# A change to a kernel

A Trainium2 kernel in raw Bass. Each change is traced through the code before it is run; then its result is given, and at the end why.

## The inputs

From the reference program:

~~~python
D_MODEL = 2048
BATCH = 1
SEQ = 256
DEPTH = 1
CHUNK = 64
MIX_WIDTH = D_MODEL
GLA_HEADS = 4
GLA_DV = MIX_WIDTH // 2 // GLA_HEADS
GLA_DK = GLA_DV // 2
GLA_GATE_RANK = 16
GLA_TAU = 16.0
RET_HEADS = 4
RET_DV = MIX_WIDTH // 2 // RET_HEADS
RET_DK = RET_DV
ROPE_BASE = 10000.0
PEER_HEADS = 8
PEER_NKEYS = 128
PEER_N = PEER_NKEYS * PEER_NKEYS
PEER_QDIM = 256
PEER_TOPK = 16
PEER_TOKEN_BLOCK = 128
LN_EPS = 1e-5
DEEPNORM_ALPHA = (2 * DEPTH) ** 0.25
DEEPNORM_BETA = (8 * DEPTH) ** -0.25
PROJ_SIZES = (GLA_HEADS * GLA_DK, GLA_HEADS * GLA_DK, GLA_HEADS * GLA_DV, GLA_HEADS * GLA_DV, GLA_GATE_RANK,
              RET_HEADS * RET_DK, RET_HEADS * RET_DK, RET_HEADS * RET_DV, RET_HEADS * RET_DV)
PROJ_COLS = sum(PROJ_SIZES)
VALUE_SLOTS = (2, 7)
kernel_name = "hybrid_gla_retention_peer_block"
_drawn_inputs = setup_inputs
def setup_inputs(seed: int = 0) -> dict:
    key = jax.random.key(seed)
    ks = jax.random.split(key, 16)
    f32 = jnp.float32
    def nrm(k, shape, scale):
        return jax.random.normal(k, shape, f32) * scale
    col_scale = jnp.concatenate([jnp.full((n,), DEEPNORM_BETA if i in VALUE_SLOTS else 1.0, f32)
                                 for i, n in enumerate(PROJ_SIZES)])
    return {
        "x": nrm(ks[0], (BATCH, SEQ, D_MODEL), 1.0),
        "w_in": nrm(ks[1], (DEPTH, D_MODEL, PROJ_COLS), D_MODEL ** -0.5) * col_scale,
        "w_gla_gate_up": nrm(ks[2], (DEPTH, GLA_GATE_RANK, GLA_HEADS * GLA_DK), GLA_GATE_RANK ** -0.5),
        "b_gla_gate": nrm(ks[3], (DEPTH, GLA_HEADS * GLA_DK), 0.1),
        "gla_norm_g": 1.0 + nrm(ks[4], (DEPTH, GLA_HEADS * GLA_DV), 0.02),
        "ret_norm_g": 1.0 + nrm(ks[5], (DEPTH, RET_HEADS * RET_DV), 0.02),
        "w_out": nrm(ks[6], (DEPTH, MIX_WIDTH, D_MODEL), MIX_WIDTH ** -0.5 * DEEPNORM_BETA),
        "ln1_g": 1.0 + nrm(ks[7], (DEPTH, D_MODEL), 0.02),
        "ln1_b": nrm(ks[8], (DEPTH, D_MODEL), 0.02),
        "w_peer_q": nrm(ks[9], (DEPTH, D_MODEL, PEER_HEADS * PEER_QDIM), D_MODEL ** -0.5),
        "peer_subkeys": nrm(ks[10], (DEPTH, PEER_HEADS, 2, PEER_NKEYS, PEER_QDIM // 2), (PEER_QDIM // 2) ** -0.5),
        "peer_u": nrm(ks[11], (DEPTH, PEER_N, D_MODEL), D_MODEL ** -0.5),
        "peer_v": nrm(ks[12], (DEPTH, PEER_N, D_MODEL), DEEPNORM_BETA),
        "ln2_g": 1.0 + nrm(ks[13], (DEPTH, D_MODEL), 0.02),
        "ln2_b": nrm(ks[14], (DEPTH, D_MODEL), 0.02),
    }
def setup_inputs(seed=0):
    import zlib
    import numpy as np
    out = dict(_drawn_inputs(seed))
    spreads = {}
    factors = {'gla_norm_g': 3.24, 'ret_norm_g': 3.302, 'ln2_g': 2.781, 'ln2_b': 2.788}
    for name, (base, spread) in spreads.items():
        noise = np.random.default_rng([zlib.crc32(name.encode()), seed]).standard_normal(out[name].shape)
        drawn = base * np.exp(spread * noise) if base else spread * noise
        out[name] = jnp.asarray(drawn.astype(out[name].dtype))
    for name, factor in factors.items():
        out[name] = (out[name] * factor).astype(out[name].dtype)
    return out
~~~

## The kernel

This version passes the check below. Parts that the changes do not touch are left out, as marked.

~~~python
import numpy as np
from contextlib import ExitStack
import concourse.bass as bass
from concourse import mybir
F32 = mybir.dt.float32
F32R = mybir.dt.float32r
U32 = mybir.dt.uint32
ALU = mybir.AluOpType
ACT = mybir.ActivationFunctionType
AX = mybir.AxisListType
P = 128
T, D = 256, 2048
TT, KT = T // P, D // P
# ... lines 14 to 16 left out
RH, RDK, RDV = 4, 256, 256
RANK = 16
PH, NK, TOPK = 8, 128, 16
COL = 512
EPS = 1e-5
ALPHA = 2 ** 0.25
LOW = -3.0e38
GQ, GV, GLR = 0, 1024, 3072
RQ, RV = GLR + RANK, GLR + RANK + 2048
U_PICK, U_TURN, U_SPREAD = 25, 51, 64
FAR = 768
# ... lines 28 to 33 stand in the diff
U_UNROLL = 72
U_TWO = 48
A_END, V_END, B_END, O_END, Q_END = 6, 10, 14, 18, 22
STEPS = 8
VRING = 8
LEAD = 3
RING, HI_RING = 8, 4
LEVELS = 6
LOG_GAMMA = np.log(1.0 - 2.0 ** (-5.0 - np.arange(RH, dtype=np.float32))).astype(np.float32)
KEEP = {"ident": P, "iota": P}
MIX = {"cos": T, "sin": T, "scan": T, "masks": (LEVELS + 1) * P, "decay": 3 * RH * P}
def constants():
    c = {}
    c["ident"] = np.eye(P, dtype=np.float32)
# ... lines 48 to 57 left out
    scale = np.float32(RDK ** -0.5)
    tiles = lambda g: [np.where(m // CH <= n // CH, np.exp(g * np.abs(m - n).astype(np.float32)), 0) * scale] * 2 + \
        [np.exp(g * (P + n - m).astype(np.float32)) * scale]
# ... lines 61 to 65 left out
def build(nc, x, w_in, w_up, b_gate, gla_g, ret_g, w_out, ln1_g, ln1_b, w_q, subkeys, peer_u, peer_v,
          ln2_g, ln2_b, keep_c, mix_c, out):
    ctx = ExitStack()
    with ctx:
        sem = lambda name: ctx.enter_context(nc.semaphore(name))
        base = -(-nc.sbuf_base // 64) * 64
        K = 1024
        def at(name, off, shape, dt=F32):
            return nc.alloc_sbuf_tensor_at(name, shape, dt, offset=base + off)
        BIG, HT, WRK, CST = 0, 128 * K, 160 * K, 200 * K
        act_w = at("act_w", BIG, [P, 2, T // 4, P // 2, 4])
        xT = at("xT", HT, [P, 2, KT, T], F32R)
        xT_hi, xT_lo = xT[:, 0], xT[:, 1]
        raw = at("raw", BIG, [P, RING, 2 * COL])
        w_lo = at("w_lo", BIG, [P, RING, 2 * COL], F32R)
        w_hi = at("w_hi", BIG + 32 * K, [P, HI_RING, 2 * COL], F32R)
# ... lines 82 to 84 left out
        x_sb = at("x_sb", WRK + 13 * K, [P, TT, D])
        o_sb = at("o_sb", WRK + 13 * K, [P, TT, D])
        gains = at("gains", BIG + 96 * K, [P, D])
        glr_raw = at("glr_raw", BIG + 80 * K, [P, KT, P])
        glr_both = at("glr_both", BIG + 64 * K, [P, KT, P], F32R)
        glr_x = at("glr_x", CST, [P, T])
        wup = at("wup", WRK + 37 * K, [P, GH * GDK])
        small = at("small", CST + 6656, [P, 200])
# ... lines 93 to 102 left out
        ln_rows = at("ln_rows", CST + 5632, [P, 2, KT])
        ln1g_sb, ln1b_sb = at("ln1g_sb", BIG + 48 * K, [P, D]), at("ln1b_sb", BIG + 56 * K, [P, D])
        x_again = at("x_again", BIG + 112 * K, [P, TT, D])
        h1_rows = at("h1_rows", BIG + 112 * K, [P, TT, D])
        n_perm = at("n_perm", BIG + 80 * K, [P, TT, D])
# ... lines 108 to 132 left out
        HALF = D // 2
# ... lines 134 to 142 left out
        h1_again = at("h1_again", BIG + 16 * K, [P, TT, D])
        sp_at = at("sp_at", CST + 4608, [P, 2, P], U32)
        sp_gate = at("sp_gate", CST + 5632, [P, P])
        sp_w = at("sp_w", CST + 6144, [P, P])
        sp_rows = at("sp_rows", HT + 16 * K, [P, S_SLOTS, FAR])
        far_sum = at("far_sum", WRK + 32 * K, [P, FAR])
        ln2g_sb = at("ln2g_sb", WRK + 32 * K, [P, D])
        ln2b_sb = at("ln2b_sb", BIG, [P, D])
        h1_dram = nc.dram_tensor("h1_dram", [T, D], F32, kind="Internal").ap()
# ... lines 152 to 161 left out
                    return tensor[:, off:off + n]
                off += n
        ident = cols(keepc, KEEP, "ident")
        iota = cols(keepc, KEEP, "iota")
        mc = lambda name: cols(mixc, MIX, name)
        bias4 = small[:, 0:4]
        stat6 = small[:, 8:8 + 96].rearrange("p (n s) -> p n s", s=6)
        mv = small[:, 104:136].rearrange("p (n s) -> p n s", s=2)
        rstd = small[:, 136:152]
        power = small[:, 152:168]
        var16 = small[:, 168:184]
# ... lines 173 to 178 stand in the diff
        glrT = at("glrT", CST + 4608, [P, T])
        ps = ctx.enter_context(nc.psum_tensor("ps", [P, 8, 512], F32))
        def bank(i, n=1):
            return ps[:, i:i + n, :].rearrange("p a b -> p (a b)")
        lvl_x = bank(6, 2)
        iota_ps = bank(6)[:, 0:P]
        pick = bank(2, 2).rearrange("p (n a) -> p n a", a=TOPK)
        def tile_w(half, il):
            return act_w[:, half, :, bass.ds(il, 1), :].rearrange("p q o t -> p q (o t)")
        def by_four(row):
            return row.rearrange("p (q t) -> p q t", t=4)
        def u_bank(i):
            return bank((0, 1, 7)[i % 3])
        def slot(j, f):
            return (4 * j + f) % UR
        keep_in, mix_in, glrw_in, wup_in = sem("keep_in"), sem("mix_in"), sem("glrw_in"), sem("wup_in")
        wup_zero, glr_half = sem("wup_zero"), sem("glr_half")
        x_in = [sem(f"x_in{i}") for i in range(4)]
        x_half, raw_half, hi_half, lo_half = sem("x_half"), sem("raw_half"), sem("hi_half"), sem("lo_half")
# ... lines 198 to 203 stand in the diff
        far_sb, lvl_free, o_mm, o_norm = sem("far_sb"), sem("lvl_free"), sem("o_mm"), sem("o_norm")
        rot_done, rs_mm, ra_done, ro_mm, ro_norm = (sem(n) for n in ("rot_done", "rs_mm", "ra_done", "ro_mm", "ro_norm"))
        sig_done, stat_done, rstd_done, gains_in = (sem(n) for n in ("sig_done", "stat_done", "rstd_done", "gains_in"))
        x2_in, ln1_in, y_half, h1_out, h1_in, h1_made = (sem(n) for n in ("x2_in", "ln1_in", "y_half", "h1_out", "h1_in", "h1_made"))
        ln1_rows_in = sem("ln1_rows_in")
        n_block = sem("n_block")
        busy_rows = sem("busy_rows")
        sk_in, sk_mm, sk_sb, score_mm, score_sb = (sem(n) for n in ("sk_in", "sk_mm", "sk_sb", "score_mm", "score_sb"))
        soft_d, soft_e, ijg_done, ijg_mm, ijg_sb = (sem(n) for n in ("soft_d", "soft_e", "ijg_done", "ijg_mm", "ijg_sb"))
        u_in = [sem(f"u_in{s}") for s in range(3)]
        ut_done, uhi_done, ulo_done, uparts_free, gelu_done, gelu_free = (
            sem(n) for n in ("ut_done", "uhi_done", "ulo_done", "uparts_free", "gelu_done", "gelu_free"))
        cross_done, u_sum = sem("cross_done"), sem("u_sum")
        iota_done, ones_done, hot_done, spread_mm, spread_free = sem("iota_done"), sem("ones_done"), sem("hot_done"), sem("spread_mm"), sem("spread_free")
        v_in = [sem(f"v_in{i}") for i in range(4)]
        v_hi_done, m_hi_done, v_lo_done, v_free, sum_done = sem("v_hi_done"), sem("m_hi_done"), sem("v_lo_done"), sem("v_free"), sem("sum_done")
        tok_in, picks_done, picks_out, picks_in, gate_in = (sem(n) for n in ("tok_in", "picks_done", "picks_out", "picks_in", "gate_in"))
        near_out, far_done = sem("near_out"), sem("far_done")
        far_out = [sem(f"far_out{s}") for s in range(2)]
        act_in = [sem(f"act_in{s}") for s in range(2)]
        row_in = [sem(f"row_in{s}") for s in range(S_SLOTS)]
        row_added, far_added = sem("row_added"), sem("far_added")
        last_in, y_done, y_pool, out_done = sem("last_in"), sem("y_done"), sem("y_pool"), sem("out_done")
        v_late, late_hi, late_lo, bank_read, gain_ps, shift_ps, shift_done, n_done = (sem(n) for n in ("v_late", "late_hi", "late_lo", "bank_read", "gain_ps", "shift_ps", "shift_done", "n_done"))
        ln_stat, ln_rstd = sem("ln_stat"), sem("ln_rstd")
        win = w_in[0]
        w_rows = lambda w, k: w[2 * k * P:2 * (k + 1) * P, :].rearrange("(k p) n -> p k n", p=P)
        wq_rows = w_q[0].rearrange("(q f l) n -> q l f n", q=4, f=KT)
        u_rows = peer_u[0].rearrange("(i b l) (q d) -> i q l b d", b=4, l=32, q=4)
        v_rows = peer_v[0].rearrange("(i j) d -> i j d", j=P)
        def raw_count(g):
            return 16 * (g + 1) if not isinstance(g, int) or g < O_END else 16 * O_END + 64 * (g + 1 - O_END)
        def used(g, k=STEPS - 1):
            return RING + STEPS * g + k + 1
# ... lines 238 to 241 left out
        def _(sp):
            def load_step(g, k, w, col):
                sp.wait_ge(step_free, STEPS * g + k + 1)
                sp.dma_start(raw[:, k, :].rearrange("p (k n) -> p k n", k=2), w_rows(w, k)[:, :, bass.ds(col, COL)]).then_inc(raw_in[k], 16)
            def load(g, w, col):
                for k in range(STEPS):
                    load_step(g, k, w, col)
            sp.sem_inc(step_free, RING)
# ... lines 250 to 263 left out
            with nc.allow_non_contiguous_dma(reason="512 bias values, one channel a partition"):
# ... lines 265 to 271 left out
            for g in range(A_END, B_END):
                half, first = divmod(g - A_END, 4)
                load(g, win, (GV if first < 2 else RV) + 2 * COL * half + COL * (first % 2))
                if g == V_END + 1:
                    sp.wait_ge(ro_mm, RH)
                    sp.dma_start(x_again[:], x[0].rearrange("(a p) d -> p a d", p=P)).then_inc(x2_in, 16)
                    with nc.allow_non_contiguous_dma(reason="2 x 2048 values, one channel a partition"):
                        for n, w in enumerate((ln1_g, ln1_b)):
                            for q in range(4):
                                sp.dma_start(ln_rows[32 * q:32 * q + 32, n, :], w[0].rearrange("(q f l) -> q l f", q=4, f=KT)[q]).then_inc(ln1_in, 16)
                if g == A_END + 2:
                    sp.wait_ge(lvl_acc, LEVELS)
                    sp.dma_start(gains[:, 0:D // 2], gla_g[0:1, :].to_broadcast([P, D // 2])).then_inc(gains_in, 16)
                    sp.dma_start(gains[:, D // 2:], ret_g[0:1, :].to_broadcast([P, D // 2])).then_inc(gains_in, 16)
            with sp.Fori(B_END, O_END - 1) as g:
                load(g, w_out[0], (g - B_END) * COL)
            half_row = lambda h: slice(h * HALF, (h + 1) * HALF)
            for k in range(STEPS):
                load_step(O_END - 1, k, w_out[0], (O_END - 1 - B_END) * COL)
                if k % 2:
                    dst, row, c = (ln1g_sb, ln1_g, half_row(k // 2)) if k < 4 else (ln1b_sb, ln1_b, half_row(k // 2 - 2))
# ... lines 293 to 295 left out
            for g in range(O_END, Q_END):
                col = (g - O_END) * COL
                for k in range(STEPS):
                    sp.wait_ge(step_free, STEPS * g + k + 1)
# ... lines 300 to 302 left out
                if g == O_END + 1:
                    sp.wait_ge(h1_made, TT)
                    sp.dma_start(h1_dram.rearrange("(a p) d -> p a d", p=P), h1_rows[:]).then_inc(h1_out, 16)
            sp.wait_ge(h1_out, 16)
            sp.wait_ge(tr_lo, 24)
# ... lines 308 to 335 left out
            sp.sem_inc(v_free, VRING)
            def load_v(i, s, freed=None):
                for h in range(2):
                    if freed is not None:
# ... lines 340 to 373 left out
            def store(a, b, done, n):
                c = slice(b * COL, (b + 1) * COL)
# ... lines 376 to 382 left out
            store(0, 3, y_pool, 2)
            store(1, 2, y_done, 5)
            store(1, 3, y_pool, 3)
            sp.wait_ge(out_done, 16 * TT * 4)
        def act_turn(act, use, c):
            act.wait_ge(tr_done, use * 8 + c + 1)
            act.activation(xT_hi[:, 2 * c:2 * c + 2, :].rearrange("p a b -> p (a b)"), bank(4 + c % 4), ACT.Copy).then_inc(tr_hi, 1)
        def act_scaled_turn(act, c):
            act.wait_ge(tr_done, 16 + c + 1)
            for k in range(2):
                z, kt = bank(4 + c % 4)[:, k * T:(k + 1) * T], 2 * c + k
# ... lines 394 to 399 stand in the diff
                for k in ks:
                    act.wait_ge(raw_in[k], raw_count(g))
                    act.wait_ge(step_free, used(g, k - HI_RING))
                    act.activation(w_hi[:, k % HI_RING, :], raw[:, k, :], ACT.Copy).then_inc(hi_done, 1)
            def evac_n(g, dst, tile):
                act.wait_ge(step_free, used(g))
                act.activation(dst[:, tile:tile + 4, :], bank(2 * (g % 2), 2).rearrange("p (a b) -> p a b", a=4), ACT.Copy).then_inc(acc_free, 1)
            def evac_t(g):
                act.wait_ge(step_free, used(g))
                act.activation(proj_v[:, :, (g - A_END) * COL:(g - A_END + 1) * COL], ps[:, 2 * (g % 2):2 * (g % 2) + 2, :], ACT.Copy).then_inc(acc_free, 1)
            def gate(g):
                act.wait_ge(step_free, used(g))
                if g > V_END:
                    act.wait_ge(acc_free, freed(g + 1))
                act.activation(sig[:], ps[:, 2 * (g % 2):2 * (g % 2) + 2, :], ACT.Sigmoid).then_inc(sig_done, 1)
            def level_exp(l):
# ... lines 416 to 420 left out
                act.activation(lvl_x, lvl_e[:].rearrange("p h t -> p (h t)"), ACT.Exp, scale=-1.0).then_inc(lvl_exp, 1)
            def later_turns(g, use, lead=LEAD):
                for k in range(4, STEPS):
                    hi_steps(g, (k,))
                    act_turn(act, use, k - 4 + lead)
                for c in range(4 + lead, 8):
# ... lines 427 to 429 left out
            act.activation(w_hi[:, 0, 0:COL], raw[:, 0, 0:COL], ACT.Copy).then_inc(hi_half, 1)
            act_turn(act, 0, 0)
            act.wait_ge(raw_in[0], 16)
            act.activation(w_hi[:, 0, COL:2 * COL], raw[:, 0, COL:2 * COL], ACT.Copy).then_inc(hi_done, 1)
# ... lines 434 to 438 left out
            later_turns(0, 0, lead=3)
# ... lines 440 to 449 left out
            for h in range(GH):
                act.activation(lvl_e[:, h, :], bank(5, 2)[:, h * T:(h + 1) * T], ACT.Abs, bias=bias4[:, h:h + 1])
            act.drain()
            hi_steps(1, (7,))
            act.activation(lvl_q[:], lvl_e[:], ACT.Exp, scale=-1.0)
            act.drain()
            act.activation(lvl_k[:], lvl_q[:], ACT.Ln, bias=1.0).then_inc(logsig_act, 1)
# ... lines 457 to 464 left out
            hi_steps(3, range(STEPS))
# ... lines 466 to 471 left out
            for g in range(A_END + 1, B_END):
                hi_steps(g, range(4))
                evac_t(g - 1) if g <= V_END else gate(g - 1)
                hi_steps(g, range(4, STEPS))
            for c in range(3):
                act_turn(act, 1, c)
                hi_steps(B_END, (c,))
            act_turn(act, 1, 3)
            gate(B_END - 1)
            for c in range(4, 8):
                hi_steps(B_END, (c - 1,))
                act_turn(act, 1, c)
            hi_steps(B_END, (7,))
            for g in range(B_END + 1, O_END):
                hi_steps(g, range(STEPS))
            hi_steps(O_END, range(4))
            for c in range(4):
# ... lines 489 to 495 stand in the diff
                act_scaled_turn(act, k)
            def evac_scores(n):
                if n == 0:
                    act.wait_ge(h1_made, TT)
                act.wait_ge(score_mm, n + 1)
                act.activation(scores[:, :, 4 * n:4 * n + 4, :].rearrange("p a r k -> p a (r k)"), ps[:, 4 + 2 * (n % 2):6 + 2 * (n % 2), :], ACT.Copy).then_inc(score_sb, 1)
            for g in range(O_END + 1, Q_END):
                hi_steps(g, (0,))
                if g > O_END + 1:
                    evac_scores(g - O_END - 2)
                hi_steps(g, (1, 2, 3))
                evac_n(g - 1, qT, 4 * (g - 1 - O_END))
                hi_steps(g, range(4, STEPS))
# ... lines 509 to 529 left out
            def ones(n):
                act.activation(act_w[:, 1, 4 * n:4 * n + 4].rearrange("p q (a i) t -> p (q a) (i t)", i=P // 4), iota.unsqueeze(1).to_broadcast([P, 8, P]),
                               ACT.Copy, bias=1.0, scale=0.0).then_inc(ones_done, 1)
            u_high(0, 0, range(4))
            u_high(0, 1, (0, 1))
            evac_n(Q_END - 1, qT, 4 * (Q_END - 1 - O_END))
# ... lines 536 to 626 left out
            def last_scaled(a, b, n):
                act.wait_ge(shift_done, n)
                act.activation(h1_again[:, a, b * COL:(b + 1) * COL], h1_again[:, a, b * COL:(b + 1) * COL], ACT.Identity,
                               bias=shift[:, a:a + 1], scale=rstd[:, a:a + 1]).then_inc(n_done, 1)
# ... lines 631 to 643 left out
        def norm_apply(dve, o, gain, shift, a, done):
            dve.scalar_tensor_tensor(o, o, mv[:, a, 0:1], gain, ALU.subtract, ALU.mult)
            dve.drain()
            dve.scalar_tensor_tensor(o, o, rstd[:, a:a + 1], shift, ALU.mult, ALU.add).then_inc(done, 1)
        def part(row, f0, n):
            return row.rearrange("p (q f l) -> p q f l", q=4, f=KT)[:, :, f0:f0 + n, :]
        def turn_lo(dve, use, c):
            dve.wait_ge(tr_hi, use * 8 + c + 1)
            sl = slice(2 * c, 2 * c + 2)
            dve.tensor_tensor(xT_lo[:, sl, :].rearrange("p a b -> p (a b)"), bank(4 + c % 4),
                              xT_hi[:, sl, :].rearrange("p a b -> p (a b)").bitcast(F32), ALU.subtract).then_inc(tr_lo, 1)
        @block.vector
        def _(dve):
            def w_low(k, done):
                dve.tensor_tensor(w_lo[:, k, 0:COL], raw[:, k, 0:COL], w_hi[:, k, 0:COL].bitcast(F32), ALU.subtract).then_inc(done, 1)
            dve.memset(hot_j[:, 0:2, :], 1.0).then_inc(busy_rows, 1)
            dve.memset(power[:], -0.5)
# ... lines 661 to 671 left out
            dve.tensor_tensor(glrT[0:STACK, :], bank(4)[0:STACK, 0:T], glr_x[0:STACK, :], ALU.add).then_inc(glrT_done, 1)
# ... lines 673 to 675 left out
            for h in range(GH):
                dve.tensor_scalar(k_out[:, h, :], bank(5, 2)[:, h * T:(h + 1) * T], bias4[:, h:h + 1], 0.0, ALU.add, ALU.min)
# ... lines 678 to 681 left out
            for h in range(GH):
                dve.tensor_tensor_scan(b_cum[:, h, :], mc("scan"), k_out[:, h, :], 0.0, ALU.mult, ALU.add)
# ... lines 684 to 718 left out
            def rotate(g):
                dve.wait_ge(step_free, used(g))
# ... lines 721 to 730 left out
                dve.tensor_tensor(dst[:, :, 1, :], t2, rot_tmp[:, :, 1, :], ALU.add).then_inc(rot_done, 1)
            x4 = lvl_x.rearrange("p (h t) -> p h t", h=GH)
            for l in range(LEVELS):
                m = CH >> (l + 1)
                blocks = lambda t: t[:].rearrange("p h (c n) -> p (h c) n", n=2 * m)
                bb = blocks(b_cum)
                if l:
                    dve.wait_ge(lvl_ready, l)
                dve.tensor_tensor(blocks(lvl_e), bb, bb[:, :, m - 1:m].to_broadcast([P, GH * T // (2 * m), 2 * m]), ALU.subtract).then_inc(lvl_diff, 1)
# ... lines 740 to 761 left out
            for h in range(GH):
                dve.wait_ge(o_mm, h + 1)
                head_stats(h)
                c = slice(h * GDV, (h + 1) * GDV)
# ... lines 766 to 770 left out
            dve.scalar_tensor_tensor(v4, v4, EPS, mva[:, :, 0:4, 1], ALU.add, ALU.add).then_inc(stat_done, 1)
# ... lines 772 to 776 left out
            def ret_norm():
# ... lines 778 to 781 left out
                dve.tensor_scalar(pairs(var16)[:, :, 4:8], mva[:, :, 4:8, 1], EPS, None, ALU.add).then_inc(stat_done, 1)
                for h in range(RH):
                    c = slice(K + h * RDV, K + (h + 1) * RDV)
# ... lines 785 to 788 left out
            def mix_block(n):
                g = V_END + n
                z = ps[:, 2 * (g % 2):2 * (g % 2) + 2, :]
# ... lines 792 to 795 left out
                for h in (2 * n, 2 * n + 1):
                    c = slice(h * GDV, (h + 1) * GDV)
# ... lines 798 to 810 left out
            for g in range(B_END, O_END - 1):
                c = slice((g - B_END) * COL, (g - B_END + 1) * COL)
                dve.wait_ge(step_free, used(g))
                dve.scalar_tensor_tensor(y_sb[:, :, c], x_again[:, :, c], float(ALPHA),
                                         ps[:, 2 * (g % 2):2 * (g % 2) + 2, :], ALU.mult, ALU.add).then_inc(acc_free, 1)
                dve.drain()
                stat_block(dve, y_sb, g - B_END)
            def y_last(a):
                g, c = O_END - 1, slice(3 * COL, 4 * COL)
                ins = dve.scalar_tensor_tensor(y_sb[:, a, c], x_again[:, a, c], float(ALPHA), ps[:, 2 * (g % 2) + a, :], ALU.mult, ALU.add)
# ... lines 821 to 827 left out
                dve.tensor_scalar(var16[:, a:a + 1], mv[:, a:a + 1, 1], EPS, None, ALU.add).then_inc(ln_stat, 1)
            in_perm = lambda row, f0, n: row.rearrange("p (f q l) -> p q f l", f=KT, q=4)[:, :, f0:f0 + n, :]
            def ln1_block(f0, n, a):
                dve.wait_ge(ln_rstd, 1 + a)
                dve.tensor_scalar(in_perm(n_perm[:, a, :], f0, n), part(y_sb[:, a, :], f0, n), mv[:, a, 0:1], rstd[:, a:a + 1],
                                  ALU.subtract, ALU.mult).then_inc(n_block, 1)
            dve.wait_ge(y_half, 1)
            y_last(0)
            dve.wait_ge(step_free, used(O_END - 1))
            y_last(1)
            for c in range(2):
                for a in range(TT):
                    ln1_block(2 * c, 2, a)
            for a in range(TT):
                ln1_block(4, 4, a)
            turn_lo(dve, 2, 0)
            for a in range(TT):
                ln1_block(8, 4, a)
            turn_lo(dve, 2, 1)
            for a in range(TT):
                ln1_block(12, 4, a)
            for c in range(2, 8):
# ... lines 850 to 859 stand in the diff
                    if three:
                        before = 2 * (ii - 1) + j // 3 + 3 * (s < 2)
                    elif isinstance(ii, int) and ii == 0:
                        before = j // 2
                    else:
                        before = (ii - U_TWO // 6) * 3 + j // 2 + 3 + (U_TWO - 6) // 3
                    dve.wait_ge(u_in[s], before * 64 + 64)
                dve.wait_ge(uparts_free, ii * 24 + 4 * j + f + 1)
                dve.transpose(u_t[:, slot(j, f), :].rearrange("p (f b l) -> p b f l", f=4, b=4),
                              u_raw[s][:].rearrange("p (b f l) -> p b f l", b=4, l=32)[:, :, 4 * f:4 * f + 4, :]).then_inc(ut_done, 1)
            def route_best(stage, part):
                a, rows = part // 4, range(4 * (part % 4), 4 * (part % 4) + 4)
                sums = range(2 * part, 2 * part + 2)
                dve.drain()
                if stage == 0:
                    dve.wait_ge(score_sb, part % 4 + 1)
# ... lines 876 to 884 left out
                elif stage == 3:
# ... lines 886 to 889 left out
                    for n in sums:
                        h = n % PH
                        dve.tensor_tensor(cand[:, n, :].rearrange("p (a b) -> p a b", a=TOPK),
                                          v[:, h, 0, :].unsqueeze(2).to_broadcast([P, TOPK, TOPK]),
                                          v[:, h, 1, :].unsqueeze(1).to_broadcast([P, TOPK, TOPK]), ALU.add)
# ... lines 895 to 916 left out
            def route_pick(s, a, stage, part):
                h0 = 4 * part
# ... lines 919 to 927 left out
                else:
                    dve.tensor_reduce(ijg[:, s, a, h0 * TOPK:(h0 + 4) * TOPK], pick, AX.X, ALU.add).then_inc(ijg_done, 1)
            def route_gates():
                dve.wait_ge(soft_e, 1)
                dve.drain()
                dve.tensor_reduce(gmax[:], tops[:], AX.X, ALU.add)
# ... lines 934 to 943 left out
            def u_add(ii, j, late=0):
                dve.wait_ge(cross_done, ii * 6 + j + 1)
                z = u_bank(j)[:, 0:T]
                dve.tensor_tensor(z, z, cross_sb[late][:], ALU.add).then_inc(u_sum, 1)
# ... lines 948 to 963 left out
            def place_picks():
# ... lines 965 to 968 left out
                dve.tensor_scalar(near, j, float(P * P // 2), tok[:, 1:2], ALU.mult, ALU.add)
                dve.tensor_scalar(far, i, float(P * P), tok[:, 0:1], ALU.mult, ALU.add)
                dve.tensor_scalar(later, i, float(P // 2), None, ALU.is_ge)
                dve.drain()
                dve.scalar_tensor_tensor(near, i, 4.0, near, ALU.mult, ALU.add)
                dve.scalar_tensor_tensor(far, j, float(P), far, ALU.mult, ALU.add)
                dve.scalar_tensor_tensor(pick_at[:, 1, :], i, float(P), j, ALU.mult, ALU.add)
# ... lines 976 to 980 left out
                dve.tensor_tensor(pick_at[:, 0, :], far, near, ALU.add).then_inc(picks_done, 1)
# ... lines 982 to 1047 left out
            def row_add(n, j):
                c, k = j % S_SLOTS, n * S_PAIR + j
# ... lines 1050 to 1052 left out
                dve.wait_ge(row_in[c], (n * 2 + j // S_SLOTS) * 16 + 16 if c < S_CHUNK[1] else n * 16 + 16)
                dve.scalar_tensor_tensor(far_sum[:], sp_rows[:, c, :], sp_w[:, slice(k, k + 1) if isinstance(n, int) else bass.ds(k, 1)], far_sum[:],
                                         ALU.mult, ALU.add).then_inc(row_added, 1)
            def weights(n, h, size):
                k = n * S_PAIR + h * S_CHUNK[0]
                k = slice(k, k + size) if isinstance(n, int) else bass.ds(k, size)
                dve.wait_ge(act_in[h], n * (16 * S_CHUNK[h]) + 16 * size)
                dve.tensor_tensor(sp_w[:, k], sp_w[:, k], sp_gate[:, k], ALU.mult)
# ... lines 1061 to 1094 left out
            for s in range(4):
                v_low(P // 4 - 2, s, 1, added=[(S_PAIRS, s)] if s < P - S_PAIRS * S_PAIR else ())
                if s == 1:
                    dve.wait_ge(h1_in, 64)
                    dve.drain()
                    far = h1_again[:, 1, D - FAR:]
                    dve.scalar_tensor_tensor(far, far, float(ALPHA), far_sum[:], ALU.mult, ALU.add).then_inc(far_added, 1)
# ... lines 1102 to 1113 left out
            def last_bank(a, b):
                c = slice(b * COL, (b + 1) * COL)
                if (a, b) != (1, 3):
# ... lines 1117 to 1119 left out
                    dve.scalar_tensor_tensor(o, o, float(ALPHA), bank(4 * a + b)[:, 0:n], ALU.mult, ALU.add).then_inc(bank_read, 1)
                dve.drain()
                dve.bn_stats(stat6[:, 4 * a + b, :], h1_again[:, a, c])
            def last_moments(a):
# ... lines 1124 to 1126 left out
                dve.tensor_scalar(var16[:, a:a + 1], mv[:, a:a + 1, 1], EPS, None, ALU.add).then_inc(ln_stat, 1)
# ... lines 1128 to 1130 left out
            def last_apply(a, b):
                c = slice(b * COL, (b + 1) * COL)
# ... lines 1133 to 1136 left out
            dve.memset(power[:], -0.5)
# ... lines 1138 to 1152 left out
        def _(pool):
            def lo_steps(g, ks):
                for k in ks:
                    pool.wait_ge(hi_done, STEPS * g + k + 1)
                    pool.tensor_tensor(w_lo[:, k, :], raw[:, k, :], w_hi[:, k % HI_RING, :].bitcast(F32), ALU.subtract).then_inc(lo_done, 1)
            def ln_power(n, c):
                pool.wait_ge(ln_stat, n)
                pool.tensor_tensor(rstd[:, c], var16[:, c], power[:, c], ALU.pow).then_inc(ln_rstd, 1)
            def head_power(n):
                pool.wait_ge(stat_done, n + 1)
                half = lambda t: t.rearrange("p (a h) -> p a h", a=TT)[:, :, 4 * n:4 * n + 4]
                pool.tensor_tensor(half(rstd), half(var16), half(power), ALU.pow).then_inc(rstd_done, 1)
            for k in range(2):
                pool.wait_ge(hi_done, k + 1)
                pool.tensor_tensor(w_lo[:, k, COL:2 * COL], raw[:, k, COL:2 * COL], w_hi[:, k, COL:2 * COL].bitcast(F32), ALU.subtract).then_inc(lo_done, 1)
            lo_steps(0, range(2, STEPS))
            with pool.Fori(1, V_END) as g:
                lo_steps(g, range(STEPS))
            lo_steps(V_END, range(2))
            head_power(0)
            lo_steps(V_END, range(2, STEPS))
            lo_steps(V_END + 1, range(STEPS))
            lo_steps(V_END + 2, range(2))
            head_power(1)
            lo_steps(V_END + 2, range(2, STEPS))
            with pool.Fori(B_END - 1, O_END) as g:
                lo_steps(g, range(STEPS))
            lo_steps(O_END, range(2))
            for a in range(TT):
                ln_power(1 + a, slice(a, a + 1))
            pool.wait_ge(n_block, 10)
            lo_steps(O_END, range(2, STEPS))
            with pool.Fori(O_END + 1, Q_END) as g:
                lo_steps(g, range(STEPS))
# ... lines 1187 to 1201 left out
            def row_gather(k):
                n, j = divmod(k, S_PAIR)
                if j >= S_SLOTS:
                    pool.wait_ge(row_added, k - S_SLOTS + 2)
                elif n:
                    pool.wait_ge(row_added, k - S_CHUNK[1] + 2)
                c = j % S_SLOTS
                pool.indirect_dma_start(sp_rows[:, c, :], None, peer_v[0], bass.IndirectOffsetOnAxis(ap=sp_at[:, 1, k:k + 1], axis=0), element_offset=D - FAR).then_inc(row_in[c], 16)
            pool.wait_ge(spread_mm, P - U_SPREAD)
            pool.wait_ge(hot_done, P - U_SPREAD)
            pool.dma_start(sp_at[:].rearrange("p s k -> p (s k)"), at_dram).then_inc(picks_in, 16)
# ... lines 1213 to 1225 stand in the diff
                    act_gather(k - S_SLOTS + S_PAIR)
            def last_gain(a, b, n):
                o, c = h1_again[:, a, b * COL:(b + 1) * COL], slice(b * COL, (b + 1) * COL)
                pool.wait_ge(n_done, n)
                pool.tensor_tensor(o, o, ln2g_sb[:, c], ALU.mult)
            def last_add(a, b):
# ... lines 1232 to 1237 stand in the diff
            last_add(0, 2)
            last_gain(0, 3, 2)
            last_add(0, 3)
            last_gain(1, 3, 3)
            last_add(1, 3)
        @block.tensor
        def _(pe):
            by_tile = lambda s, a, k: s[:, a, k * P:(k + 1) * P]
            def turn(src, use, c, ready, n):
                q = use * 8 + c
                pe.wait_ge(ready, n)
                if c >= 4:
                    pe.wait_ge(tr_lo, q - 3)
                for k in range(2):
                    for a in range(TT):
                        o = (k * TT + a) * P
                        ins = pe.transpose(bank(4 + c % 4)[:, o:o + P], by_tile(src, a, 2 * c + k), ident)
                ins.then_inc(tr_done, 1)
            def three(o, lh, ll, rh, rl, start, stop, lint=False):
                pe.matmul(o, lh, rh, start=start, stop=False, skip_group_check=lint)
                pe.matmul(o, lh, rl, start=False, stop=False, skip_group_check=lint)
                return pe.matmul(o, ll, rh, start=False, stop=stop, skip_group_check=lint)
# ... lines 1260 to 1264 left out
            def steps_n(g, ks=range(STEPS), between=None):
                for k in ks:
                    if k == 0:
                        acc_wait(g)
                    if g == 0 and k < 2:
                        pe.wait_ge(lo_half, k + 1)
                    else:
                        pe.wait_ge(lo_done, STEPS * g + k + 1)
                    for kt in (2 * k, 2 * k + 1):
                        if between and kt % 2:
                            between()
                        if g == 0 and k < 2 and kt % 2:
                            pe.wait_ge(lo_done, k + 1)
                        for n in range(4):
                            c = slice(kt % 2 * COL + n * P, kt % 2 * COL + (n + 1) * P)
                            o = ps[:, 2 * (g % 2) + n // 2, (n % 2) * T:(n % 2 + 1) * T]
# ... lines 1281 to 1286 stand in the diff
                        acc_wait(g)
                    pe.wait_ge(lo_done, STEPS * g + k + 1)
                    for kt in (2 * k, 2 * k + 1):
                        c = slice(kt % 2 * COL, (kt % 2 + 1) * COL)
                        for a in range(TT):
                            t = slice(a * P, (a + 1) * P)
                            ins = three(ps[:, 2 * (g % 2) + a, :], xT_hi[:, kt, t], xT_lo[:, kt, t], w_hi[:, k % HI_RING, c], w_lo[:, k, c],
                                        kt == 0, kt == KT - 1)
                    ins.then_inc(step_free, 1)
            def turned_group(g, steps, src, use, ready, lead=LEAD):
                for c in range(lead):
                    turn(src, use, c, *ready(c))
                for k in range(STEPS):
                    pe.wait_ge(tr_lo, 8 * use + k + 1)
                    steps(g, (k,))
                    if k + lead < 8:
                        turn(src, use, k + lead, *ready(k + lead))
            pe.sem_inc(acc_free, 2)
# ... lines 1305 to 1311 left out
            turn(x_sb, 0, 0, *ready(0))
            for k in range(STEPS):
                pe.wait_ge(tr_lo, k + 1)
                if k < 2:
                    steps_n(0, (k,), between=lambda: turn(x_sb, 0, k + 1, *ready(k + 1)))
                else:
                    steps_n(0, (k,))
                if 0 < k < 6:
                    turn(x_sb, 0, k + 2, *ready(k + 2))
            pe.wait_ge(glrw_lo, 1)
            for kt in range(KT):
                ins = pe.matmul(bank(4), glr_both[:, kt, :], xT[:, :, kt, :], start=kt == 0, stop=kt == KT - 1)
            ins.then_inc(glr_done, 1)
            steps_n(1, range(3))
# ... lines 1326 to 1330 left out
            steps_n(1, range(3, STEPS))
            steps_n(2)
# ... lines 1333 to 1355 left out
            for n in range(LEVELS + 1):
                steps = steps_n if 3 + n // 2 < A_END else steps_t
# ... lines 1358 to 1361 left out
            steps_t(A_END, range(4, STEPS))
# ... lines 1363 to 1385 left out
            steps_t(A_END + 2, range(4, STEPS))
# ... lines 1387 to 1395 left out
            steps_t(A_END + 3, range(6, STEPS))
# ... lines 1397 to 1400 left out
            steps_t(V_END, range(4, STEPS))
# ... lines 1402 to 1404 left out
            steps_t(V_END + 1, range(1, STEPS))
# ... lines 1406 to 1409 left out
            for c in range(4):
                steps_t(B_END - 1, (c + 3,))
                turn(o_sb, 1, c, *mixed(c))
            steps_t(B_END - 1, (7,))
            for k in range(STEPS):
                pe.wait_ge(tr_lo, 8 + k + 1)
                steps_t(B_END, (k,))
                if k < 4:
                    turn(o_sb, 1, k + 4, *mixed(k + 4))
            for g in range(B_END + 1, O_END - 1):
                steps_t(g)
            g = O_END - 1
            steps_t(g, range(STEPS - 2))
            pe.wait_ge(lo_done, STEPS * g + STEPS)
            for a in range(TT):
                for k in (STEPS - 2, STEPS - 1):
                    for kt in (2 * k, 2 * k + 1):
                        c, t = slice(kt % 2 * COL, (kt % 2 + 1) * COL), slice(a * P, (a + 1) * P)
                        ins = three(ps[:, 2 * (g % 2) + a, :], xT_hi[:, kt, t], xT_lo[:, kt, t], w_hi[:, k % HI_RING, c], w_lo[:, k, c], False, kt == KT - 1)
                    if a:
                        ins.then_inc(step_free, 1)
                if a == 0:
                    ins.then_inc(y_half, 1)
            pe.wait_ge(sk_in, 16)
            for c in range(4):
                for k in range(4):
                    ins = pe.transpose(bank(4 + c)[:, k * P:(k + 1) * P], sk_raw[:, 4 * c + k, :], ident)
                ins.then_inc(sk_mm, 1)
# ... lines 1438 to 1444 stand in the diff
                    pe.wait_ge(score_sb, n - 1)
                for a in range(TT):
                    for k in range(4):
                        r = 4 * n + k
                        ins = pe.matmul(bank(4 + 2 * (n % 2) + a)[:, k * NK:(k + 1) * NK], qT[:, r, a * P:(a + 1) * P], skT[:, r, :], start=True, stop=True)
                ins.then_inc(score_mm, 1)
            pe.sem_inc(uparts_free, UR)
            for g in range(O_END + 1, Q_END):
                steps_n(g, range(4))
                if g == O_END + 1:
                    pe.wait_ge(tr_lo, 24)
                query_scores(g - O_END - 1)
                steps_n(g, range(4, STEPS))
# ... lines 1458 to 1464 left out
            def u_tile(ii, j, begun=True, spreads=False, first=False, weighed=True):
# ... lines 1466 to 1471 left out
                for f in range(4):
# ... lines 1473 to 1476 left out
                    for k in range(4):
                        c = slice(k * P, (k + 1) * P)
                        kt = 4 * f + k
                        pe.matmul(acc, u_hi[:, r, c], xT[:, :, kt, :], start=kt == 0, stop=False)
                        ins = pe.matmul(acc[:, 0:T], u_lo[:, r, c], xT_hi[:, kt, :], start=False, stop=kt == KT - 1)
# ... lines 1482 to 1495 left out
            for s in range(3):
                for a in range(TT):
                    o = (s * TT + a) * P
                    ins = pe.transpose(bank(4, 2)[:, o:o + P], ijg[:, s, a, :], ident)
# ... lines 1500 to 1509 left out
            def v_products(s, h, a, start=False, last=False, stop=False, cs=range(2)):
                t = slice(a * P, (a + 1) * P)
# ... lines 1512 to 1557 left out
def kernel(**inputs):
# ... lines 1559 to 1567 left out
    args.append(nc.dram_tensor("out_0", (1, T, D), F32, kind="ExternalOutput").ap())
# ... lines 1569 to 1571 left out
~~~

## The check

Each version is built for the chip and then run in the instruction-level simulator with its race detector on. The run must end, and the outputs must be finite and agree with the reference within bounds. A version can fail by a data race, a semaphore race, a deadlock, NaN or inf, wrong values, a read of memory that it has not written, or a refusal by the build. The simulator fills memory that was never written with NaN and refuses most reads of bytes that still belong to an earlier tile.

## Change 1, to the kernel above

~~~diff
--- before.py
+++ after.py
@@ -28,6 +28,7 @@
 S_CHUNK, S_FIRST = (5, 4), 2
 S_PAIR = sum(S_CHUNK)
 S_SLOTS = S_CHUNK[0]
+S_AHEAD = 2
 S_PAIRS = P // S_PAIR
 LN2_TURN = P // 4 - 1
 UR = 6
@@ -173,6 +174,7 @@
         last_e = small[:, 184:200]
         shift = small[:, 184:186]
         gmax = small[:, 184:200]
+        pool_spare = small[:, 199:200]
         LOW_ROW = 32
         STACK = LOW_ROW + RANK
         wup_sb = wup[0:STACK, :]
@@ -198,6 +200,7 @@
         raw_in = [sem(f"raw_in{i}") for i in range(RING)]
         step_free, hi_done, lo_done, acc_free = sem("step_free"), sem("hi_done"), sem("lo_done"), sem("acc_free")
         tr_done, tr_hi, tr_lo = sem("tr_done"), sem("tr_hi"), sem("tr_lo")
+        first_tr, first_hi, head_hi = sem("first_tr"), sem("first_hi"), sem("head_hi")
         glrw_hi, glrw_lo, glr_done, glrT_done, logit_done = (sem(n) for n in ("glrw_hi", "glrw_lo", "glr_done", "glrT_done", "logit_done"))
         logsig_act, b_done, decay_act, decay_d, decay_done = (sem(n) for n in ("logsig_act", "b_done", "decay_act", "decay_d", "decay_done"))
         lvl_diff, lvl_exp, lvl_ready, lvl_mm, lvl_acc = (sem(n) for n in ("lvl_diff", "lvl_exp", "lvl_ready", "lvl_mm", "lvl_acc"))
@@ -394,6 +397,14 @@
                 act.activation(z, z, ACT.Identity, bias=ln_rows[:, 1, kt:kt + 1], scale=ln_rows[:, 0, kt:kt + 1])
             act.drain()
             act.activation(xT_hi[:, 2 * c:2 * c + 2, :].rearrange("p a b -> p (a b)"), bank(4 + c % 4), ACT.Copy).then_inc(tr_hi, 1)
+        def act_first_turn(act):
+            for k in range(2):
+                act.wait_ge(first_tr, k + 1)
+                act.activation(xT_hi[:, k, :], bank(4)[:, k * T:(k + 1) * T], ACT.Identity, bias=ln_rows[:, 1, k:k + 1], scale=ln_rows[:, 0, k:k + 1]).then_inc(first_hi, 1)
+            for k in range(2):
+                z = bank(4)[:, k * T:(k + 1) * T]
+                ins = act.activation(z, z, ACT.Identity, bias=ln_rows[:, 1, k:k + 1], scale=ln_rows[:, 0, k:k + 1])
+            ins.then_inc(tr_hi, 1)
         @block.scalar
         def _(act):
             def hi_steps(g, ks):
@@ -489,7 +500,8 @@
                 act.wait_ge(sk_mm, c + 1)
                 act.activation(skT[:, 4 * c:4 * c + 4, :].rearrange("p a b -> p (a b)"), bank(4 + c), ACT.Copy).then_inc(sk_sb, 1)
             act.wait_ge(ln1_in, 128)
-            for c in range(4):
+            act_first_turn(act)
+            for c in range(1, 4):
                 act_scaled_turn(act, c)
             for k in range(4, STEPS):
                 hi_steps(O_END, (k,))
@@ -850,10 +862,16 @@
                 turn_lo(dve, 2, c)
             dve.wait_ge(ln1_rows_in, 64)
             for a in range(TT):
-                dve.tensor_tensor(part(h1_rows[:, a, :], 0, KT), in_perm(n_perm[:, a, :], 0, KT), part(ln1g_sb[:], 0, KT), ALU.mult)
+                for f in (0, KT // 2):
+                    dve.wait_ge(step_free, used(O_END + 1, 2 * a + f // 8))
+                    dve.tensor_tensor(part(h1_rows[:, a, :], f, KT // 2), in_perm(n_perm[:, a, :], f, KT // 2), part(ln1g_sb[:], f, KT // 2), ALU.mult)
             dve.drain()
             for a in range(TT):
-                dve.tensor_tensor(h1_rows[:, a, :], h1_rows[:, a, :], ln1b_sb[:], ALU.add).then_inc(h1_made, 1)
+                for h in range(2):
+                    c = slice(h * D // 2, (h + 1) * D // 2)
+                    dve.wait_ge(step_free, used(O_END + 1, 4 + 2 * a + h))
+                    ins = dve.tensor_tensor(h1_rows[:, a, c], h1_rows[:, a, c], ln1b_sb[:, c], ALU.add)
+                ins.then_inc(h1_made, 1)
             def u_quarter(ii, j, f, three=False):
                 s = j % 3 if three else j % 2
                 if f == 0:
@@ -1213,13 +1231,15 @@
             pool.wait_ge(near_out, 64)
             pool.wait_ge(picks_in, 16)
             pool.wait_ge(uparts_free, UR + 4 * P)
-            for k in range(S_SLOTS):
+            for k in range(S_AHEAD):
                 row_gather(k)
             for s in range(2):
                 pool.wait_ge(far_out[s], 16 * P // 4)
             pool.dma_start(sp_gate[:], gate_dram).then_inc(gate_in, 16)
             for k in range(S_PAIR):
                 act_gather(k)
+            for k in range(S_AHEAD, S_SLOTS):
+                row_gather(k)
             for k in range(S_SLOTS, P):
                 row_gather(k)
                 if k - S_SLOTS + S_PAIR < P:
@@ -1232,6 +1252,10 @@
                 o, c = h1_again[:, a, b * COL:(b + 1) * COL], slice(b * COL, (b + 1) * COL)
                 pool.drain()
                 pool.tensor_tensor(o, o, ln2b_sb[:, c], ALU.add).then_inc(y_pool, 1)
+            pool.drain()
+            pool.tensor_tensor(pool_spare, power[:, 8:9], power[:, 9:10], ALU.mult)
+            pool.drain()
+            pool.tensor_tensor(pool_spare, power[:, 8:9], power[:, 9:10], ALU.add)
             ln_power(3, slice(0, 1))
             last_gain(0, 2, 1)
             ln_power(4, slice(1, 2))
@@ -1281,6 +1305,18 @@
                             ins = three(o, w_hi[:, k % HI_RING, c], w_lo[:, k, c], xT_hi[:, kt, :], xT_lo[:, kt, :],
                                         kt == 0 and n % 2 == 0, kt == KT - 1, lint=True)
                     ins.then_inc(step_free, 1)
+            def upper_four(g, kt):
+                for w in (w_hi, w_lo):
+                    for n in range(4):
+                        c = slice(kt * COL + n * P, kt * COL + (n + 1) * P)
+                        o = ps[:, 2 * (g % 2) + n // 2, (n % 2) * T:(n % 2 + 1) * T]
+                        pe.matmul(o, w[:, 0, c], xT_hi[:, kt, :], start=kt == 0 and w is w_hi and n % 2 == 0, stop=False, skip_group_check=True)
+            def lower_four(g, kt):
+                for n in range(4):
+                    c = slice(kt * COL + n * P, kt * COL + (n + 1) * P)
+                    o = ps[:, 2 * (g % 2) + n // 2, (n % 2) * T:(n % 2 + 1) * T]
+                    ins = pe.matmul(o, w_hi[:, 0, c], xT_lo[:, kt, :], start=False, stop=False, skip_group_check=True)
+                return ins
             def steps_t(g, ks=range(STEPS)):
                 for k in ks:
                     if k == 0:
@@ -1438,7 +1474,30 @@
             pe.wait_ge(acc_free, freed(O_END))
             keep_busy(bank(0)[:, 0:T], xT_hi[:, KT - 1, :], 8)
             pe.wait_ge(sk_sb, 4)
-            turned_group(O_END, steps_n, n_perm, 2, lambda c: (n_block, 2 * c + 2 if c < 2 else 2 * (c // 2) + 4), lead=4)
+            blocks = lambda c: (n_block, 2 * c + 2 if c < 2 else 2 * (c // 2) + 4)
+            pe.wait_ge(*blocks(0))
+            for k in range(2):
+                for a in range(TT):
+                    ins = pe.transpose(bank(4)[:, (k * TT + a) * P:(k * TT + a + 1) * P], by_tile(n_perm, a, k), ident)
+                ins.then_inc(first_tr, 1)
+            pe.sem_inc(tr_done, 1)
+            turn(n_perm, 2, 1, *blocks(1))
+            pe.wait_ge(lo_done, STEPS * O_END + 1)
+            for kt in range(2):
+                pe.wait_ge(first_hi, kt + 1)
+                upper_four(O_END, kt)
+            for c in (2, 3):
+                turn(n_perm, 2, c, *blocks(c))
+            pe.wait_ge(tr_lo, 17)
+            for kt in range(2):
+                ins = lower_four(O_END, kt)
+            ins.then_inc(step_free, 1)
+            turn(n_perm, 2, 4, *blocks(4))
+            for k in range(1, STEPS):
+                pe.wait_ge(tr_lo, 16 + k + 1)
+                steps_n(O_END, (k,))
+                if k + 4 < 8:
+                    turn(n_perm, 2, k + 4, *blocks(k + 4))
             def query_scores(n):
                 pe.wait_ge(acc_free, freed(O_END + n + 2))
                 if n >= 2:
~~~

### Trace

1. The hunks, in order:
 - `S_AHEAD = 2`: a gather count.
 - `pool_spare = small[:, 199:200]`: a view inside `last_e` and `gmax` (184:200).
 - `first_tr`, `first_hi`, `head_hi`: new semaphores.
 - `act_first_turn`: ACT reads bank 4 by halves, writes `xT_hi` k = 0, 1, then rewrites bank 4 in place.
 - The ACT call: `act_first_turn`, then `act_scaled_turn` for c = 1..3.
 - DVE `h1_rows`: split into pieces, each behind a `step_free` wait.
 - Pool gathers: 2 rows, 9 act gathers, then rows 2..4.
 - Pool tail: two small ops that read `power[:, 8:10]` and write `pool_spare`.
 - PE `upper_four` and `lower_four`: step 0 of group 18 in two parts, banks 0 and 1.
 - The PE sequence for O_END, with bank 4 transposed in halves.

2. Semaphore counts of the new turn. Turn 0 formerly made `tr_done` 17; `pe.sem_inc(tr_done, 1)` now does that. ACT for c = 1 waits for 16 + 1 + 1 = 18, which needs turn 1's own increment. The early sequencer increment exposes nothing, since turn 0 is guarded by `first_tr` 1 and 2. `tr_hi` gets one increment, 17, so `turn_lo(dve, 2, 0)` with its wait for 17 matches. `head_hi` is never used in the printed lines.

3. Bank 4 in halves. PE runs, for k = 0, two transposes into `bank(4)` columns 0..255, the last incrementing `first_tr` to 1. With no wait between, it runs k = 1 into columns 256..511 of the same bank. ACT does `act.wait_ge(first_tr, 1)` and at once reads `bank(4)[:, 0:256]`. Does anything hold the k = 1 transposes until that read ends, or hold the read until they end? PE waits for `first_hi` only after turn 1; ACT's wait for `first_tr` 2 comes only after its first read. So a PE write and an ACT read of one bank, on all four quadrants, are unordered. The Trainium skill's page "PSUM — Partial Sum Buffer" says that two engines on one bank × quadrant at once collide, even at disjoint columns, and that the hardware does not arbitrate. `act_scaled_turn` waited for the whole bank; the new path lost that. This one stays open as a fault.

4. Rest of the ACT turn. The second loop rewrites z after both halves are transposed. `xT_hi` gets the same affine result directly, and z keeps it in fp32, so `turn_lo` subtracts matching values. PE's next write to bank 4 is turn 4, which waits for `tr_lo` ≥ 20 - 3 = 17. That closes the bank's reuse. Prior content of bank 4 was the subkeys, and `pe.wait_ge(sk_sb, 4)` precedes.

5. The split products. Group 18 uses banks 0 and 1, and `acc_free` is waited before `keep_busy`. `upper_four(18, 0)` starts only with w_hi and n = 0 and n = 2, one start per bank, before n = 1 and 3, as in `steps_n`. The w_lo products and `lower_four` use start False. The three products hi·hi, lo·hi and hi·lo are all present for kt 0 and 1. `lo_done` 145 covers both weight parts for k = 0, and the `lower_four` part waits for `tr_lo` 17. `step_free` gets its one increment for step 0. Numbers hold.

6. Could this order deadlock? PE waits for `first_hi` 1, which needs ACT past `ln1_in` 128; ACT needs only `first_tr`. PE waits for `tr_lo` 17, where DVE needs `tr_hi` 17 and its `ln1_block` calls, which need no PE product of group 18. Turns 2 and 3 wait for `n_block` 6, and DVE makes 4 + 2 = 6 before `turn_lo` 0. No cycle.

7. The `h1_rows` waits. `used(19, k)` = 8 + 152 + k + 1, so 161..164 for the multiplies and 165..168 for the adds. `h1_made` 2 therefore needs group 19 finished. Who waits for `h1_made`? SP does so after issuing all eight loads of group 19; ACT does in `evac_scores(0)` at g = 20, after `hi_steps(19, ...)` and `evac_n(18, ...)`. `query_scores(0)` on PE waits for an accumulator freed by that evacuation, and for `tr_lo` 24, which DVE makes before these pieces. Group 19 completes without `h1_made`, so no cycle. The pieces f = 0, 8 and the column halves cover 2048 columns, and a drain lies between multiply and add.

8. Gathers. Rows 0, 1, then nine act gathers, then 2, 3, 4, then 5 onward. Each of the first five goes to its own slot, none with a wait, and DVE takes them by `row_in[c]`. The counts on each slot are unchanged. The body of `act_gather` is left out; only the relative order of independent gathers has moved in the printed lines.

9. The Pool tail. Before `ln_power(3, ...)` Pool now reads `power[:, 8:10]`, bytes of `small[:, 152:168]`. Near its end DVE runs `dve.memset(power[:], -0.5)` again. Is the read ordered with it? The last Pool wait is in `row_gather(127)`: n = 14, j = 1, hence `row_added` 127 - 4 + 2 = 125. Rows are still to be added then, and the memset stands after the adds of rows 126 and 127 in DVE order. So Pool does not wait for the memset. In the other direction, neither spare op increments anything, and `pool.drain()` covers only Pool. The next Pool increment is `ln_power(3)`, after `ln_stat` 3. The gather's `row_in` shows only that the gather was issued and landed, and the spare ops follow it. Printed lines hold no edge between read and write; DVE lines 1102 to 1113 and 1133 to 1136 are left out, but Pool has no increment there for them to wait on. A second data race.

10. Write side of `pool_spare`. Column 199 overlaps `last_e` and `gmax`, both used in earlier phases; `shift` is 184:186, which does not reach it. The two spare writes are separated by a drain. SBUF operands and mult/add are legal on Pool. No value fault follows.

11. Weighing. Values, counts and waits come out right, and no cycle was found. Two accesses lack order: PE's second half of bank 4 against ACT's read of the first half, and Pool's read of `power` against DVE's memset. The first is met earlier in the run and is a bank conflict, with PE's transposes directly behind the increment that releases ACT. The forecast is a data race.

Verdict before the run: it fails with a data race (chance of passing: 10 in 100).

### Result

The version failed with a data race.

~~~text
PsumBankConflict: PSUM bank conflict (core 0): Activation READ(ps) and the earlier PE WRITE(ps) both use PSUM bank 4, partitions 0-31, and nothing orders them: the earlier instruction is PE instruction #2540 and engine Activation is only synchronized with PE instructions through #2538.
Prior Instruction I-11110 :  PE Matmult out=[dt.float32@ps_set+2432:[[4096, 128], [1, 128]]] in=[dt.float32@keepc_65_set:[[256, 128], [1, 128]], dt.float32@n_perm_83_set+2176:[[4096, 128], [1, 128]]] start_tensor_calc=True stop_tensor_calc=True is_transpose=True tile_size=(128, 128) tile_position=(0, 0)  update:S[first_tr]++1
Current Instruction I-1884 : ACT Activation wait:S[first_tr]>=1 out=[dt.float32r@xT_50_set:[[8192, 128], [1, 256]]] in=[dt.float32@ps_set+2048:[[4096, 128], [1, 256]], dt.float32@ln_rows_78_set+16:[[32, 128], [1, 1]], dt.float32@ln_rows_78_set:[[32, 128], [1, 1]], 0] func=ActivationFunctionType.Identity  update:S[first_hi]++1
~~~

## Trying a fix

Step 3 found it: PE #2540 is the last `first_tr` 2 transpose, at 2432 = 2048 + 384 in bank 4, while ACT, synchronized through #2538, reads from 2048. PE must wait for `first_hi` 1. Step 9's unordered `power` read is mended too, by reading `pool_spare` itself.

~~~diff
--- before.py
+++ after.py
@@ -1254,7 +1254,7 @@
                 pool.tensor_tensor(o, o, ln2b_sb[:, c], ALU.add).then_inc(y_pool, 1)
             pool.drain()
-            pool.tensor_tensor(pool_spare, power[:, 8:9], power[:, 9:10], ALU.mult)
+            pool.tensor_tensor(pool_spare, pool_spare, pool_spare, ALU.mult)
             pool.drain()
-            pool.tensor_tensor(pool_spare, power[:, 8:9], power[:, 9:10], ALU.add)
+            pool.tensor_tensor(pool_spare, pool_spare, pool_spare, ALU.add)
             ln_power(3, slice(0, 1))
             last_gain(0, 2, 1)
@@ -1478,4 +1478,6 @@
             pe.wait_ge(*blocks(0))
             for k in range(2):
+                if k:
+                    pe.wait_ge(first_hi, 1)
                 for a in range(TT):
                     ins = pe.transpose(bank(4)[:, (k * TT + a) * P:(k * TT + a + 1) * P], by_tile(n_perm, a, k), ident)
~~~

The second pair of transposes now follows ACT's first read, and ACT's second read already waits for `first_tr` 2. ACT's first read needs only `first_tr` 1 and `ln1_in`, so no cycle arises. Pool no longer touches `power`; column 199 was likely written through `gmax`, which Pool's write already had to follow. The remaining risk is a fault hidden in the moved gathers or the new `h1_rows` waits, whose surroundings are partly left out. Chance of passing: 77 in 100.

The patched version read memory that it had not written, or went out of bounds.

~~~text
RuntimeError: Attempt to read data for sbuf tensor small_64 (id: 21) accessed memory that's potentially conflicting with
  - cross_late_111 (line 75, 
~~~

### A second try, on top of the first

The bank conflict is gone, but the first try's patch at the Pool tail was wrong. The message, cut after `cross_late_111 (line 75,`, refuses a read of `small_64` bytes that another tensor has covered. `pool_spare` is `small[:, 199:200]`; the patch made it an input, which the change had only written. Its earlier write as `gmax` no longer counts once `cross_late` lies over those bytes; the extent of `cross_late` is left out, so the match is likely. Going back to `power[:, 8:10]` would restore the read that is unordered with `dve.memset(power[:], -0.5)`. The two operations need an operand that is written in full, still live and ordered before Pool. `sp_gate` is such a one: Pool's own DMA fills it, `gate_in` marks its landing, and DVE only reads it in the printed `weights`.

~~~diff
--- before.py
+++ after.py
@@ -1254,7 +1254,8 @@
                 pool.tensor_tensor(o, o, ln2b_sb[:, c], ALU.add).then_inc(y_pool, 1)
             pool.drain()
-            pool.tensor_tensor(pool_spare, pool_spare, pool_spare, ALU.mult)
+            pool.wait_ge(gate_in, 16)
+            pool.tensor_tensor(pool_spare, sp_gate[:, 0:1], sp_gate[:, 1:2], ALU.mult)
             pool.drain()
-            pool.tensor_tensor(pool_spare, pool_spare, pool_spare, ALU.add)
+            pool.tensor_tensor(pool_spare, sp_gate[:, 0:1], sp_gate[:, 1:2], ALU.add)
             ln_power(3, slice(0, 1))
             last_gain(0, 2, 1)
~~~

Both inputs are now columns that the gate DMA wrote, and the wait for `gate_in` 16 counts that one printed increment, so it is met before the tail. `pool_spare` is only written, as in the change. The write must follow the last use of `cross_late`, which the wait for `row_added` 125 likely supplies through DVE. What remains is an unseen increment of `gate_in`, a later user of the `sp_gate` bytes, or a hidden fault elsewhere. Chance of passing: 80 in 100.

The patched version passed the check.

The pass confirms that the wait for `first_hi` 1 cures the bank conflict; the patched version was not run on a chip. It gives up the overlap of the k = 1 transposes, and of turn 1 behind them on PE, with ACT's first read. That `power` raced with the `memset` was never run, and the wait for `gate_in` was not tested alone. Both tries guessed at left-out lines. The message names `cross_late`, and the run passed once the two operations no longer read `pool_spare`, so the refused read was that of column 199. That `gmax` had been written over that column stays unproven, and would not have been enough. The first try's sentence that Pool no longer touches `power` holds only for the two spare operations: `ln_power` still reads `power`, after its wait for `ln_stat`.

## Why change 1 failed

Before the change, `act_scaled_turn` waited on `tr_done`, raised only by the last of the four transposes, so ACT never read bank 4 while PE was still filling it.

The deciding rule is in the message, and the Trainium skill's PSUM page states it too: two engines on one bank × quadrant at once collide, even at disjoint columns, with no arbitration. The chip is exposed to an error and wrong reads whenever the two overlap.

The trace in hindsight. The forecast was right, and step 3 decided it. Recounted and holding: 17 and 18 on `tr_done`, 145 on `lo_done`, 6 on `n_block`, 161 to 168 on `step_free`, 125 on `row_added`. Step 9's second race, Pool's read of `power[:, 8:10]` against DVE's `memset`, was not run: the checker stopped earlier, and both tries had already moved that read. It is likely, and the patched version lacks it because those reads moved to `sp_gate`. Steps 8, 9 and 10 lean partly on left-out lines: `act_gather`, parts of the DVE tail, and the uses of `last_e`. Step 10's list of what overlaps column 199 also lacks `cross_late`, whose lines are left out; that column may be written there, but not read as `small`.

To carry over. When one hand-over of a PSUM bank is split into partial semaphore increments, check that PE's next write goes to another bank or to other quadrants, or that the write and the read are ordered one way or the other; disjoint columns of the same bank do not protect the reader.
